# A change to a kernel

A Trainium2 kernel in Tile for eight cores. Each change is traced through the code before it is run; then its result is given, and at the end why.

## The reference

~~~python
import jax, jax.numpy as jnp
from jax import lax
import numpy as np
D_MODEL = 1024
BATCH = 1
SEQ = 512
DEPTH = 1
POOL_WINDOWS = (2, 4, 8, 16)
POOL_GROUPS = len(POOL_WINDOWS)
POOL_WIDTH = D_MODEL
POOL_GROUP = POOL_WIDTH // POOL_GROUPS
SGU_CHUNK = 128
SGU_WIDTH = D_MODEL
SGU_HEADS = 8
SGU_HEAD_DIM = SGU_WIDTH // SGU_HEADS
N_BRANCHES = 2
IN_WIDTH = POOL_WIDTH + 2 * SGU_WIDTH + N_BRANCHES * D_MODEL
D_FF = 2816
CONV_WIDTH = 3
PLE_DIM = 256
EPS = 1e-6
kernel_name = "hybrid_pool_sgu_convffn_ple"
def rmsnorm(x, g):
    xf = x.astype(jnp.float32)
    y = xf * lax.rsqrt(jnp.mean(xf * xf, axis=-1, keepdims=True) + EPS)
    return (y * g.astype(jnp.float32)).astype(x.dtype)
def pool_mixer(h, w_pool, pool_scale):
    T = h.shape[1]
    hf = h.astype(jnp.float32)
    c = jnp.cumsum(hf, axis=1)
    t = jnp.arange(T)
    outs = []
    for gi, w in enumerate(POOL_WINDOWS):
        sl = slice(gi * POOL_GROUP, (gi + 1) * POOL_GROUP)
        cg = c[..., sl]
        prev = jnp.pad(cg, ((0, 0), (w, 0), (0, 0)))[:, :T]
        cnt = jnp.minimum(t + 1, w).astype(jnp.float32)[None, :, None]
        outs.append((cg - prev) / cnt - hf[..., sl])
    pooled = jnp.stack(outs, axis=2).astype(h.dtype)
    y = jnp.einsum('btgc,gcd->btgd', pooled, w_pool)
    return y.reshape(h.shape) * pool_scale
def spatial_gating(z_uv, sgu_norm, w_spatial, b_spatial):
    B, T, _ = z_uv.shape
    z = jax.nn.gelu(z_uv, approximate=False)
    u, v = z[..., :SGU_WIDTH], z[..., SGU_WIDTH:]
    v = rmsnorm(v, sgu_norm)
    nc = T // SGU_CHUNK
    v = v.reshape(B, nc, SGU_CHUNK, SGU_HEADS, SGU_HEAD_DIM)
    mask = jnp.tril(jnp.ones((SGU_CHUNK, SGU_CHUNK), dtype=w_spatial.dtype))
    ws = w_spatial * mask[None]
    mixed = jnp.einsum('hts,bnshd->bnthd', ws, v)
    mixed = mixed + jnp.transpose(b_spatial)[None, None, :, :, None]
    return u * mixed.reshape(B, T, SGU_WIDTH)
def conv_ffn(h, w_up, conv_w, conv_b, w_down):
    T = h.shape[1]
    up = h @ w_up
    up_pad = jnp.pad(up, ((0, 0), (CONV_WIDTH - 1, 0), (0, 0)))
    conv = conv_b
    for k in range(CONV_WIDTH):
        conv = conv + conv_w[k] * up_pad[:, k:k + T]
    a, b = conv[..., :D_FF], conv[..., D_FF:]
    return (jax.nn.gelu(a, approximate=False) * b) @ w_down
def setup_float32(seed: int = 0) -> dict:
    key = jax.random.key(0)
    ks = jax.random.split(key, 24)
    f32 = jnp.float32
    L, D = DEPTH, D_MODEL
    def nrm(k, shape, scale):
        return jax.random.normal(k, shape, f32) * scale
    def gain(k, shape):
        return 1.0 + 0.05 * jax.random.normal(k, shape, f32)
    return {
        "x": nrm(ks[0], (BATCH, SEQ, D), 1.0),
        "p": nrm(ks[1], (DEPTH, BATCH, SEQ, PLE_DIM), 1.0),
        "mix_norm": gain(ks[2], (L, D)),
        "w_in": nrm(ks[3], (L, D, IN_WIDTH), D ** -0.5),
        "w_pool": nrm(ks[4], (L, POOL_GROUPS, POOL_GROUP, POOL_GROUP), POOL_GROUP ** -0.5),
        "pool_scale": gain(ks[5], (L, POOL_WIDTH)),
        "sgu_norm": gain(ks[6], (L, SGU_WIDTH)),
        "w_spatial": nrm(ks[7], (L, SGU_HEADS, SGU_CHUNK, SGU_CHUNK), 0.5 * SGU_CHUNK ** -0.5),
        "b_spatial": gain(ks[8], (L, SGU_HEADS, SGU_CHUNK)),
        "w_branch_a": nrm(ks[9], (L, POOL_WIDTH, D), POOL_WIDTH ** -0.5),
        "w_branch_b": nrm(ks[10], (L, SGU_WIDTH, D), SGU_WIDTH ** -0.5),
        "w_out": nrm(ks[11], (L, D, D), D ** -0.5),
        "ffn_norm": gain(ks[12], (L, D)),
        "w_up": nrm(ks[13], (L, D, 2 * D_FF), D ** -0.5),
        "conv_w": nrm(ks[14], (L, CONV_WIDTH, 2 * D_FF), CONV_WIDTH ** -0.5),
        "conv_b": nrm(ks[15], (L, 2 * D_FF), 0.02),
        "w_down": nrm(ks[16], (L, D_FF, D), D_FF ** -0.5),
        "ple_norm": gain(ks[17], (L, D)),
        "w_ple_gate": nrm(ks[18], (L, D, D), D ** -0.5),
        "w_ple": nrm(ks[19], (L, PLE_DIM, D), PLE_DIM ** -0.5),
        "final_norm": gain(ks[20], (D,)),
    }
def reference_float32(x, p, mix_norm, w_in, w_pool, pool_scale, sgu_norm, w_spatial, b_spatial,
              w_branch_a, w_branch_b, w_out, ffn_norm, w_up, conv_w, conv_b, w_down,
              ple_norm, w_ple_gate, w_ple, final_norm):
    o_uv = POOL_WIDTH
    o_gate = POOL_WIDTH + 2 * SGU_WIDTH
    for i in range(DEPTH):
        h = rmsnorm(x, mix_norm[i])
        z = h @ w_in[i]
        z_pool = z[..., :o_uv]
        z_uv = z[..., o_uv:o_gate]
        z_gate = z[..., o_gate:]
        y_a = pool_mixer(z_pool, w_pool[i], pool_scale[i]) @ w_branch_a[i]
        y_b = spatial_gating(z_uv, sgu_norm[i], w_spatial[i], b_spatial[i]) @ w_branch_b[i]
        gates = jax.nn.sigmoid(z_gate.astype(jnp.float32)).astype(x.dtype)
        g_a, g_b = gates[..., :D_MODEL], gates[..., D_MODEL:]
        x = x + (g_a * y_a + g_b * y_b) @ w_out[i]
        h = rmsnorm(x, ffn_norm[i])
        x = x + conv_ffn(h, w_up[i], conv_w[i], conv_b[i], w_down[i])
        gate = jax.nn.sigmoid((rmsnorm(x, ple_norm[i]) @ w_ple_gate[i]).astype(jnp.float32)).astype(x.dtype)
        x = x + gate * (p[i] @ w_ple[i])
    return rmsnorm(x, final_norm)
_drawn_inputs = setup_float32
def setup_float32(seed=0):
    import zlib
    import numpy as np
    out = dict(_drawn_inputs(seed))
    spreads = {}
    factors = {'sgu_norm': 22.593,
     'b_spatial': 3.796,
     'conv_b': 4.319,
     'ple_norm': 74.622,
     'pool_scale': 4.297,
     'ffn_norm': 3.277}
    for name, (base, spread) in spreads.items():
        noise = np.random.default_rng([zlib.crc32(name.encode()), seed]).standard_normal(out[name].shape)
        drawn = base * np.exp(spread * noise) if base else spread * noise
        out[name] = __import__('jax').numpy.asarray(drawn.astype(out[name].dtype))
    for name, factor in factors.items():
        out[name] = (out[name] * factor).astype(out[name].dtype)
    return out
def setup_inputs():
    return {k: jnp.asarray(v).astype(jnp.bfloat16) for k, v in setup_float32(0).items()}
def reference(**inputs):
    out = reference_float32(**{k: v.astype(jnp.float32) for k, v in inputs.items()})
    return jax.tree.map(lambda v: v.astype(jnp.bfloat16), out)
~~~

## The kernel

This version passes the check below.

~~~python
from contextlib import ExitStack
import numpy as np
import ml_dtypes
from concourse import mybir
import concourse.bass as bass
from concourse.libnrt import logical_to_physical_core_id, get_dma_mask_from_physical, PhysicalAddress
ALL = ("core_a", "core_b", "hbm")
def input_shard_spec():
    pair = ("core_a", "core_b")
    return {
        "x": (None, "hbm", None),
        "p": (None, None, ALL, None),
        "w_pool": (None, pair, None, None),
        "pool_scale": (None, pair),
        "sgu_norm": (None, pair),
        "w_spatial": (None, pair, None, None),
        "b_spatial": (None, pair, None),
        "w_branch_a": (None, None, "hbm"),
        "w_branch_b": (None, None, "hbm"),
        "w_out": (None, None, "hbm"),
        "w_down": (None, ALL, None),
    }
def core_tables():
    t = np.zeros((8, 128, 296), np.float32)
    for core in range(8):
        th = core % 2
        w = 2 << (core // 2)
        for n in range(2):
            for s in range(128):
                for o in range(128):
                    if 0 <= o - s < w:
                        t[core, s, n * 128 + o] = 1.0 / (min(o + 1, w) if n == 0 and th == 0 else w)
                t[core, s, n * 128 + s] -= 1.0
        for o in range(16):
            for s in range(128):
                if o + 128 - s < w:
                    t[core, s, 256 + o] = 1.0 / w
            for s in range(16):
                if th and o + 16 - s < w:
                    t[core, s, 272 + o] = 1.0 / w
        t[core, :, 288 + th::2] = 1.0
    return t.astype(ml_dtypes.bfloat16)
def kernel(tc, ins, outs):
    nc = tc.nc
    bf = mybir.dt.bfloat16
    f32 = mybir.dt.float32
    i32 = mybir.dt.int32
    AF = mybir.ActivationFunctionType
    OP = mybir.AluOpType
    AX = mybir.AxisListType
    G = [list(range(8))]
    ds = bass.ds
    EPS = 1e-6
    tab_d = nc.inline_tensor(core_tables(), name="core_tab")
    id_d = nc.inline_tensor(np.eye(128, dtype=ml_dtypes.bfloat16), name="ident_tab")
    with tc.sbuf_pool(name="sb", bufs=1) as sb, tc.psum_pool(name="ps", bufs=8) as ps, ExitStack() as stack:
        def T(shape, dt, name, tag=None, bufs=None):
            return sb.tile(shape, dt, name=name, tag=tag or name, bufs=bufs)
        def P(shape, dt, name):
            return ps.tile(shape, dt, name=name, tag="bank")
        xh = T([16, 1024], bf, "xh")
        xo = T([128, 512], bf, "xo")
        vall = T([128, 8, 2], f32, "vall")
        rab = T([128, 8, 4, 64], bf, "rab")
        grc = T([128, 8, 2, 64], bf, "grc")
        mp = [T([128, 2, 128], bf, "mp%d" % i) for i in range(2)]
        xall = [T([128, 8, 256], bf, "xall%d" % i) for i in range(2)]
        s1all = T([128, 8, 1], f32, "s1all")
        drcv = [T([128, 8, 2, 64], bf, "drcv%d" % i) for i in range(4)]
        oall = T([64, 8, 1024], bf, "oall")
        received = [xh, xo, vall, rab, grc, *mp, *xall, s1all, *drcv, oall]
        cc = stack.enter_context(tc.collective(replica_groups=G, shared_outs=[t[:] for t in received], sems=len(received)))
        sems = list(cc.sems)
        stack.enter_context(tc.manual_schedule())
        def arms():
            for arm in tc.SwitchCoreId([mybir.EngineType.Pool], n=512):
                lg = arm.logical
                def phys(rank):
                    return logical_to_physical_core_id((lg - lg % 8 + rank) % 128, arm.node_id_4, trn_type="TRN2")
                def send(out, in_, recv, to):
                    dst = phys(to)
                    mask = get_dma_mask_from_physical(arm.pa.phys, dst)
                    cc.remote_dma(out, in_, remote_sem=recv, pid=PhysicalAddress.from_phys(dst).pnc,
                                  routing_id=arm.pa.rid, dma_engine_mask=mask)
                    return bin(mask).count("1")
                total = sum(bin(get_dma_mask_from_physical(phys(q), phys(0))).count("1") for q in range(8))
                yield lg % 8, send, total
        def to_partner(out, in_):
            recv = sems.pop()
            for me, send, _ in arms():
                n = send(out, in_, recv, me ^ 1)
            return lambda: cc.wait_inc(recv, n, acquire=[out])
        def bcast(out, in_, **pattern):
            recv = sems.pop()
            inc = cc.remote_dma_broadcast_einops(out, in_, remote_sem=recv, **pattern)
            return lambda: cc.wait_inc(recv, inc, acquire=[out])
        def after(load, inst):
            tc.add_manual_dep(load.ins, inst.ins.name,
                              mybir.DependencyInfo(mybir.DependencyClass.Sync, mybir.DependencyReason.DATA),
                              reason="load order")
            return load
        xs = T([128, 2, 1024], bf, "xs")
        ident = T([128, 128], bf, "ident")
        mrow = T([8, 128], bf, "mrow")
        nc.scalar.dma_start(out=ident[:], in_=id_d[:, :])
        nc.sync.dma_start(out=xs[:, 0, :], in_=ins["x"][0, 0:128, :])
        nc.sync.dma_start(out=mrow[:], in_=ins["mix_norm"][0].rearrange("(k p) -> k p", p=128))
        nc.sync.dma_start(out=xs[:, 1, :], in_=ins["x"][0, 128:256, :])
        nc.scalar.preload_act_table(AF.Gelu)
        pid = nc.sync.partition_id()
        th = pid % 2
        tg = pid // 2
        wv = T([128, 8, 256], bf, "wv")
        wp = T([128, 8, 256], bf, "wp")
        wu = T([128, 8, 256], bf, "wu")
        wga = T([128, 8, 2, 128], bf, "wga")
        wgb = T([128, 8, 2, 128], bf, "wgb")
        w_in_v = ins["w_in"][0].rearrange("(k p) c -> p k c", p=128)
        w_gate_v = ins["w_in"][0].rearrange("(k p) (s h c) -> p k s h c", p=128, s=5, h=2)
        tab = T([128, 296], bf, "tab")
        wpool = T([128, 2, 256], bf, "wpool")
        crow = T([8, 352], bf, "crow")
        for w, off in ((wv, 2048), (wp, 0), (wu, 1024)):
            nc.sync.dma_start(out=w[:], in_=w_in_v[:, :, ds(off + tg * 256, 256)])
            if off == 2048:
                nc.sync.dma_start(out=tab[:], in_=tab_d[ds(pid, 1), :, :].rearrange("a p c -> p (a c)"))
        nc.sync.dma_start(out=crow[0:6, :], in_=ins["conv_w"][0].rearrange("k (h c) -> (k h) c", h=2)[:, ds(pid * 352, 352)])
        nc.sync.dma_start(out=crow[6:8, :], in_=ins["conv_b"][0].rearrange("(h c) -> h c", h=2)[:, ds(pid * 352, 352)])
        nc.sync.dma_start(out=wpool[:], in_=ins["w_pool"][0, 0].rearrange("(i p) c -> p i c", p=128))
        ws = T([128, 2, 128], bf, "ws")
        nc.gpsimd.dma_start(out=ws[:], in_=ins["w_spatial"][0].rearrange("h t s -> t h s"))
        bsp = T([128, 2, 128], bf, "bsp")
        nc.gpsimd.dma_start(out=bsp[:].rearrange("p h t -> p (h t)"),
                            in_=ins["b_spatial"][0].rearrange("(o h) t -> o (h t)", o=1).to_broadcast([128, 256]))
        tril = T([128, 128], bf, "tril")
        nc.gpsimd.memset(tril[:], 1.0)
        nc.gpsimd.affine_select(out=tril[:], in_=tril[:], compare_op=OP.is_ge, fill=0.0, base=0,
                                pattern=[[1, 128]], channel_multiplier=-1)
        recv = sems.pop()
        for me, send, _ in arms():
            g, a = me // 2, me % 2
            rows = xs[(g % 2) * 64:(g % 2) * 64 + 64, g // 2, :]
            n = send(xh[:], xs[112:128, 1, :], recv, me ^ 1)
            n += send(xo[a * 64:(a + 1) * 64, :], rows[:, (1 - a) * 512:(2 - a) * 512], recv, me ^ 1)
            n += send(xo[a * 64:(a + 1) * 64, :], rows[:, a * 512:(a + 1) * 512], recv, me)
        cc.wait_inc(recv, n, acquire=[xh[:], xo[:]])
        vrow = T([28, 128], bf, "vrow")
        for i, n in enumerate(("ffn_norm", "ple_norm", "final_norm")):
            src = ins[n]
            src = src[0, :] if len(src.shape) == 2 else src[:]
            nc.gpsimd.dma_start(out=vrow[i * 8:(i + 1) * 8, :], in_=src.rearrange("(k p) -> k p", p=128))
        for i, n in enumerate(("pool_scale", "sgu_norm")):
            nc.gpsimd.dma_start(out=vrow[24 + 2 * i:26 + 2 * i, :], in_=ins[n][0].rearrange("(k p) -> k p", p=128))
        ss = T([128, 2], f32, "ss")
        ssh = T([16, 1], f32, "ssh")
        ones = T([128, 128], bf, "ones")
        nc.vector.memset(ones[:], 1.0)
        onesf = T([128, 128], f32, "onesf")
        nc.vector.memset(onesf[:], 1.0)
        epst = T([128, 1], f32, "epst")
        nc.vector.memset(epst[:], EPS)
        def warm(n, w=128):
            q = P([128, 128], f32, "warm")
            for _ in range(n):
                nc.tensor.matmul(q[:, 0:w], lhsT=ones[:], rhs=ones[:, 0:w], start=True, stop=True)
        def rsqrt_steps(out, x, tag):
            sh = list(x.shape)
            a = T(sh, f32, tag + "_a")
            b = T(sh, f32, tag + "_b")
            v = nc.vector
            yield v.tensor_scalar(a[:].bitcast(i32), x[:].bitcast(i32), 1, None, op0=OP.logical_shift_right)
            yield v.tensor_scalar(out[:].bitcast(i32), a[:].bitcast(i32), -1.0, float(0x5F3759DF), op0=OP.mult, op1=OP.add)
            for _ in range(2):
                yield v.tensor_tensor(b[:], out[:], out[:], op=OP.mult)
                yield v.scalar_tensor_tensor(b[:], b[:], -0.5, x[:], op0=OP.mult, op1=OP.mult)
                yield v.scalar_tensor_tensor(out[:], b[:], 1.5, out[:], op0=OP.add, op1=OP.mult)
        def rsqrt(out, x, tag):
            for _ in rsqrt_steps(out, x, tag):
                pass
        warm(22)
        xT = T([128, 8, 272], bf, "xT")
        junk = T([128, 1024], bf, "junk")
        junk2 = T([128, 1024], bf, "junk2")
        KD = 5
        nc.vector.scalar_tensor_tensor(junk2[:], xs[:, 0, :], 1.0, xs[:, 0, :], op0=OP.mult, op1=OP.mult,
                                       accum_out=ss[:, 0:1])
        nc.scalar.activation(junk[:], xs[:, 1, :], AF.Square, accum_out=ss[:, 1:2])
        gmix = T([128, 8], f32, "gmix")
        for t in range(2):
            xp = P([128, 8, 128], bf, "xp")
            for k in range(8):
                nc.tensor.transpose(xp[:, k, :], xs[:, t, k * 128:(k + 1) * 128], ident[:])
            if t == 0:
                identf = T([128, 128], f32, "identf")
                nc.vector.tensor_copy(identf[:], ident[:])
                mps = P([128, 8], bf, "mps")
                nc.tensor.transpose(mps[:], mrow[:], ident[0:8, 0:8])
                nc.vector.tensor_copy(gmix[:], mps[:])
            nc.vector.tensor_tensor(xT[:, 0:KD, t * 128:(t + 1) * 128], xp[:, 0:KD, :],
                                    gmix[:, 0:KD].unsqueeze(2).to_broadcast([128, KD, 128]), op=OP.mult)
            for k in range(KD, 8):
                nc.scalar.activation(xT[:, k, t * 128:(t + 1) * 128], xp[:, k, :], AF.Copy, scale=gmix[:, k:k + 1])
        ms = T([128, 2], f32, "ms")
        nc.vector.tensor_scalar(ms[:], ss[:], 1.0 / 1024, EPS, op0=OP.mult, op1=OP.add)
        r = T([128, 2], f32, "r")
        rsqrt(r, ms, "r")
        def ztok(w, nm):
            q = [P([128, 256], f32, nm + str(t)) for t in range(2)]
            for t in range(2):
                for k in range(8):
                    nc.tensor.matmul(q[t][:], lhsT=xT[:, k, t * 128:(t + 1) * 128], rhs=w[:, k, :],
                                     start=(k == 0), stop=(k == 7))
            return q
        vg = T([128, 2, 256], bf, "vg")
        vss = T([128, 2], f32, "vss")
        dg = T([128, 4, 128], f32, "dg")
        vq = ztok(wv, "vq")
        for t in range(2):
            nc.vector.tensor_scalar(dg[:, t, :], identf[:], r[:, t:t + 1], None, op0=OP.mult)
        for t in range(2):
            gel = nc.scalar.activation(vg[:, t, :], vq[t][:], AF.Gelu, scale=r[:, t:t + 1])
            nc.vector.scalar_tensor_tensor(junk2[:, 0:256], vg[:, t, :], 1.0, vg[:, t, :], op0=OP.mult, op1=OP.mult,
                                           accum_out=vss[:, t:t + 1])
        vsnd = T([128, 8, 2], f32, "vsnd")
        nc.vector.tensor_tensor(vsnd[:], vss[:].unsqueeze(1).to_broadcast([128, 8, 2]),
                                tab[:, 288:296].unsqueeze(2).to_broadcast([128, 8, 2]), op=OP.mult)
        got_v = bcast(vall[:], vsnd[:], rearrange="R p S f -> S p R f")
        got_v()
        for i, w in enumerate((wga, wgb)):
            for h in range(2):
                ld = nc.sync.dma_start(out=w[:, :, h], in_=w_gate_v[:, :, 3 + i, h, ds(tg * 128, 128)])
                if i == h == 0:
                    after(ld, gel)
        w_ba = T([128, 8, 512], bf, "w_ba")
        w_bb = T([128, 8, 512], bf, "w_bb")
        def load_branch(n, w):
            v = ins[n][0].rearrange("(k p) c -> p k c", p=128)
            return [nc.sync.dma_start(out=w[:, h * 4:h * 4 + 4, :], in_=v[:, h * 4:h * 4 + 4, :]) for h in range(2)]
        load_branch("w_branch_a", w_ba)
        rbq = P([128, 256], f32, "rbq")
        for t in range(2):
            nc.tensor.matmul(rbq[:, t * 128:(t + 1) * 128], lhsT=onesf[:], rhs=dg[:, t, :], start=True, stop=True)
        rb = T([128, 256], f32, "rb")
        nc.scalar.activation(rb[:], rbq[:], AF.Copy)
        nc.scalar.activation(junk[0:16, :], xh[:], AF.Square, accum_out=ssh[:])
        def zc(w, nm, between=None):
            q = P([128, 2, 256], f32, nm)
            for j in range(2):
                for k in range(8):
                    nc.tensor.matmul(q[:, j, :], lhsT=w[:, k, j], rhs=xT[:, k, 0:256], start=(k == 0), stop=(k == 7))
                if j == 0 and between:
                    between()
            return q
        def scaled(q, nm):
            z = T([128, 2, 256], f32, nm + "_s", tag="zc", bufs=2)
            last = nc.vector.tensor_tensor(z[:], q[:], rb[:].unsqueeze(1).to_broadcast([128, 2, 256]), op=OP.mult)
            return z, last
        hp = P([128, 8, 16], bf, "hp")
        for k in range(8):
            nc.tensor.transpose(hp[:, k, :], xh[:, k * 128:(k + 1) * 128], ident[0:16, 0:16])
        nc.vector.tensor_tensor(xT[:, :, 256:272], hp[:], gmix[:].unsqueeze(2).to_broadcast([128, 8, 16]), op=OP.mult)
        zq = ztok(wp, "zq")
        uq = zc(wu[:].rearrange("p k (j c) -> p k j c", j=2), "uq")
        zhq = P([16, 256], f32, "zhq")
        for k in range(8):
            nc.tensor.matmul(zhq[:], lhsT=xT[:, k, 256:272], rhs=wp[:, k, :], start=(k == 0), stop=(k == 7))
        wsp = P([128, 2, 128], bf, "wsp")
        wsT = T([128, 2, 128], bf, "wsT")
        for j in range(2):
            nc.tensor.transpose(wsp[:, j, :], ws[:, j, :], ident[:])
        zpool = T([128, 2, 256], bf, "zpool")
        u = T([128, 2, 256], bf, "u")
        nc.vector.tensor_tensor(wsT[:], wsp[:], tril[:].unsqueeze(1).to_broadcast([128, 2, 128]), op=OP.mult)
        vsum = T([128, 2], f32, "vsum")
        msh = T([16, 1], f32, "msh")
        rv = T([128, 2], f32, "rv")
        rh = T([16, 1], f32, "rh")
        nc.vector.tensor_reduce(vsum[:], vall[:].rearrange("p r f -> p f r"), axis=AX.X, op=OP.add)
        nc.vector.tensor_scalar(msh[:], ssh[:], 1.0 / 1024, EPS, op0=OP.mult, op1=OP.add)
        nc.vector.tensor_scalar(vsum[:], vsum[:], 1.0 / 1024, EPS, op0=OP.mult, op1=OP.add)
        for i, _ in enumerate(zip(rsqrt_steps(rv, vsum, "rv"), rsqrt_steps(rh, msh, "rh"))):
            if i in (1, 4):
                nc.vector.tensor_scalar(zpool[:, i // 4, :], zq[i // 4][:], r[:, i // 4:i // 4 + 1], None, op0=OP.mult)
        vn = T([128, 2, 256], bf, "vn")
        for t in range(2):
            nc.vector.tensor_scalar(vn[:, t, :], vg[:, t, :], rv[:, t:t + 1], None, op0=OP.mult)
        uz, _ = scaled(uq, "uz")
        nc.scalar.activation(u[:], uz[:], AF.Gelu)
        sab = T([128, 8, 4, 64], bf, "sab")
        sabv = sab[:].rearrange("p (g h) x i -> p h x g i", h=2)
        mx = P([128, 2, 256], f32, "mx")
        for j in range(2):
            for n in range(2):
                nc.tensor.matmul(mx[:, j, n * 128:(n + 1) * 128], lhsT=vn[:, n, j * 128:(j + 1) * 128], rhs=wsT[:, j, :],
                                 start=True, stop=True)
        vps = P([128, 28], bf, "vps")
        nc.tensor.transpose(vps[:], vrow[:], ident[0:28, 0:28])
        vcol = T([128, 28], f32, "vcol")
        nc.scalar.activation(vcol[:], vps[:], AF.Copy)
        gffn, gple, gfin = (vcol[:, i * 8:i * 8 + 8] for i in range(3))
        zh = T([16, 256], bf, "zh")
        nc.vector.tensor_scalar(zh[:], zhq[:], rh[:, 0:1], None, op0=OP.mult)
        mxs = T([128, 2, 256], f32, "mxs")
        for j in range(2):
            nc.vector.scalar_tensor_tensor(
                mxs[:, j, :].rearrange("p (n t) -> p n t", n=2), mx[:, j, :].rearrange("p (n t) -> p n t", n=2),
                vcol[:, 26 + j:27 + j], bsp[:, j, :].unsqueeze(1).to_broadcast([128, 2, 128]), op0=OP.mult, op1=OP.add)
        nc.vector.tensor_tensor(sabv[:, 0, 2:4], mxs[:].rearrange("p j (g i) -> p j g i", i=64),
                                u[:].rearrange("p j (g i) -> p j g i", i=64), op=OP.mult)
        pT = P([128, 2, 256], f32, "pT")
        pTs = T([128, 2, 256], bf, "pTs")
        for j in range(2):
            c = slice(j * 128, (j + 1) * 128)
            nc.tensor.matmul(pT[:, j, 0:128], lhsT=zpool[:, 0, c], rhs=tab[:, 0:128], start=True, stop=False)
            nc.tensor.matmul(pT[:, j, 0:16], lhsT=zh[:, c], rhs=tab[0:16, 272:288], start=False, stop=True)
            nc.tensor.matmul(pT[:, j, 128:256], lhsT=zpool[:, 1, c], rhs=tab[:, 128:256], start=True, stop=False)
            nc.tensor.matmul(pT[:, j, 128:144], lhsT=zpool[:, 0, c], rhs=tab[:, 256:272], start=False, stop=True)
        nc.scalar.activation(pTs[:], pT[:], AF.Copy)
        gout = T([128, 8, 2, 64], bf, "gout")
        goutv = gout[:].rearrange("p (g h) k i -> p k h g i", h=2)
        aq = P([128, 2, 256], f32, "aq")
        def pool_mm():
            for j in range(2):
                for i in range(2):
                    nc.tensor.matmul(aq[:, j, :], lhsT=wpool[:, i, j * 128:(j + 1) * 128], rhs=pTs[:, i, :],
                                     start=(i == 0), stop=(i == 1))
        gaq = zc(wga, "gaq", pool_mm)
        aev = [nc.scalar.activation(sabv[:, 0, j], aq[:, j, :].rearrange("p (g i) -> p g i", i=64), AF.Copy,
                                    scale=vcol[:, 24 + j:25 + j]) for j in range(2)]
        nc.vector.tensor_copy(sabv[:, 1], sabv[:, 0])
        after(load_branch("w_branch_b", w_bb)[0], aev[1])
        bcast(rab[:], sab[:], rearrange="R p S x i -> S p R x i")()
        gaz, _ = scaled(gaq, "gaz")
        nc.scalar.activation(goutv[:, 0], gaz[:].rearrange("p h (g i) -> p h g i", i=64), AF.Tanh, scale=0.5)
        gbq = zc(wgb, "gbq")
        gbz, _ = scaled(gbq, "gbz")
        gb_done = nc.scalar.activation(goutv[:, 1], gbz[:].rearrange("p h (g i) -> p h g i", i=64), AF.Tanh, scale=0.5)
        bcast(grc[:], gout[:], rearrange="R p S k i -> S p R k i")()
        w_o = T([128, 8, 512], bf, "w_o")
        for i, h in enumerate((th, 1 - th)):
            ld = nc.sync.dma_start(out=w_o[:, i * 4:i * 4 + 4, :],
                                   in_=ins["w_out"][0, ds(h * 512, 512), :].rearrange("(k p) c -> p k c", p=128))
            if i == 0:
                after(ld, gb_done)
        xop = P([128, 4, 128], bf, "xop")
        for k in range(4):
            nc.tensor.transpose(xop[:, k, :], xo[:, k * 128:(k + 1) * 128], ident[:])
        xoT = T([128, 4, 128], bf, "xoT")
        nc.vector.tensor_copy(xoT[:], xop[:])
        rabv = rab[:].rearrange("p (q a) x i -> p q x a i", a=2)
        def branch(w, br, nm):
            q = P([128, 4, 128], f32, nm)
            for kh in range(2):
                for n in range(4):
                    for k in range(kh * 4, kh * 4 + 4):
                        nc.tensor.matmul(q[:, n, :], lhsT=w[:, k, n * 128:(n + 1) * 128],
                                         rhs=rabv[:, k // 2, br * 2 + k % 2], start=(kh == n == k == 0), stop=(n == 3 and k == 7))
            return q
        cps = P([128, 3, 8], bf, "cps")
        for j in range(3):
            n = 128 if j < 2 else 96
            nc.tensor.transpose(cps[0:n, j, :], crow[:, j * 128:j * 128 + n], ident[0:8, 0:8])
        cv = T([128, 3, 8], f32, "cv")
        nc.scalar.activation(cv[:, 0:2, :], cps[:, 0:2, :], AF.Copy)
        nc.scalar.activation(cv[0:96, 2, :], cps[0:96, 2, :], AF.Copy)
        dgc = T([96, 2, 3, 96], bf, "dgc")
        for s in range(2):
            for tap in range(3):
                nc.scalar.activation(dgc[:, s, tap, :], ident[0:96, 0:96], AF.Copy,
                                     scale=cv[0:96, 2, 2 * tap + s:2 * tap + s + 1])
        gk = grc[:].rearrange("p (q a) k i -> p q k a i", a=2)
        def v4(x):
            return x.rearrange("p q (a i) -> p q a i", a=2)
        w_up = T([128, 2, 2, 2, 2, 352], bf, "w_up")
        upv = ins["w_up"][0].rearrange("(h i j p) (s c) -> p i h j s c", p=128, h=2, i=2, s=2)
        def load_up(i, h, gate=None):
            for j in range(2):
                ld = nc.sync.dma_start(out=w_up[:, i, h, j], in_=upv[:, i, h, j, :, ds(pid * 352, 352)])
                if j == 0 and gate is not None:
                    after(ld, gate)
        def fold_norm(i, h, j, eng):
            k = h * 4 + i * 2 + j
            if eng is nc.scalar:
                eng.activation(w_up[:, i, h, j], w_up[:, i, h, j], AF.Copy, scale=gffn[:, k:k + 1])
            else:
                eng.tensor_scalar(w_up[:, i, h, j], w_up[:, i, h, j], gffn[:, k:k + 1], None, op0=OP.mult)
        load_up(0, 0)
        load_up(0, 1)
        ya = branch(w_ba, 0, "ya")
        yb = branch(w_bb, 1, "yb")
        ma = T([128, 4, 128], f32, "ma")
        nc.vector.scalar_tensor_tensor(v4(ma[:]), gk[:, :, 0], 1.0, v4(ya[:]), op0=OP.add, op1=OP.mult)
        mb = T([128, 4, 128], f32, "mb")
        mo = [T([128, 2, 128], bf, "mo%d" % i) for i in range(2)]
        for i in range(2):
            s = slice(2 * i, 2 * i + 2)
            nc.vector.scalar_tensor_tensor(v4(mb[:, s, :]), gk[:, s, 1], 1.0, v4(yb[:, s, :]), op0=OP.add, op1=OP.mult)
            mo_done = nc.vector.tensor_tensor(mo[i][:], ma[:, s, :], mb[:, s, :], op=OP.add)
            to_partner(mp[i][:], mo[i][:])()
        load_up(1, 0, mo_done)
        oq = [P([128, 2, 128], f32, "oq%d" % i) for i in range(2)]
        x1 = [T([128, 2, 128], bf, "x1_%d" % i) for i in range(2)]
        sq1 = T([128, 4, 128], bf, "sq1")
        def out_mm(i, ks):
            for k in ks:
                src = (mo if k < 4 else mp)[(k % 4) // 2]
                for n in range(2):
                    c = (i * 2 + n) * 128
                    nc.tensor.matmul(oq[i][:, n, :], lhsT=w_o[:, k, c:c + 128], rhs=src[:, k % 2, :],
                                     start=(k == n == 0), stop=(n == 1 and k == 7))
        for i in range(2):
            out_mm(i, range(4))
        for h in range(2):
            for j in range(2):
                fold_norm(0, h, j, nc.scalar)
        for i in range(2):
            out_mm(i, range(4, 8))
            x1i = nc.vector.scalar_tensor_tensor(x1[i][:], oq[i][:], 0.5, xoT[:, 2 * i:2 * i + 2, :], op0=OP.mult, op1=OP.add)
            nc.scalar.activation(sq1[:, 2 * i:2 * i + 2, :], x1[i][:], AF.Square)
            bcast(xall[i][:], x1[i][:].rearrange("p j t -> p (j t)"), repeat="R p f -> S p R f")()
            if i:
                load_up(1, 1, x1i)
        st1 = P([128, 1], f32, "st1")
        for k in range(4):
            nc.tensor.matmul(st1[:], lhsT=sq1[:, k, :], rhs=ones[:, 0:1], start=(k == 0), stop=(k == 3))
        s1 = T([128, 1], f32, "s1")
        nc.vector.tensor_scalar(s1[:], st1[:], 1.0 / 1024, EPS / 2, op0=OP.mult, op1=OP.add)
        bcast(s1all[:], s1[:], repeat="R p f -> S p R f")()
        pm = T([64, 256], bf, "pm")
        nc.sync.dma_start(out=pm[:], in_=ins["p"][0, 0])
        w_dn = T([128, 3, 1024], bf, "w_dn")
        nc.sync.dma_start(out=w_dn[:, 0:2, :], in_=ins["w_down"][0, 0:256, :].rearrange("(k p) c -> p k c", p=128))
        nc.sync.dma_start(out=w_dn[0:96, 2, :], in_=ins["w_down"][0, 256:352, :])
        xres = T([128, 8, 64], bf, "xres")
        for i in range(2):
            for h in range(2):
                nc.sync.dma_start(
                    out=xres[:, h * 4 + i * 2:h * 4 + i * 2 + 2, :],
                    in_=xall[i][:, ds((pid % 4) * 2 + h, 1), :].rearrange("p o (j t) -> p (o j) t", j=2)[:, :, ds((pid // 4) * 64, 64)])
        w_ple = T([128, 2, 1024], bf, "w_ple")
        nc.sync.dma_start(out=w_ple[:], in_=ins["w_ple"][0].rearrange("(k p) c -> p k c", p=128))
        w_g = T([128, 8, 1024], bf, "w_g")
        gv = ins["w_ple_gate"][0].rearrange("(k p) c -> p k c", p=128)
        for h in range(2):
            nc.sync.dma_start(out=w_g[:, :, h * 512:(h + 1) * 512], in_=gv[:, :, h * 512:(h + 1) * 512])
        for h in range(2):
            fold_norm(1, h, 0, nc.scalar)
            fold_norm(1, h, 1, nc.vector)
        def up_mm(q, j, s, i):
            n = 128 if j < 2 else 96
            for h in range(2):
                for jj in range(2):
                    nc.tensor.matmul(q[0:n].rearrange("p (a g i) -> p a g i", a=2, g=4),
                                     lhsT=w_up[:, i, h, jj, s, j * 128:j * 128 + n],
                                     rhs=xall[i][:].rearrange("p (g h) (j a i) -> p h j a g i", h=2, j=2, a=2)[:, h, jj],
                                     start=(i == h == jj == 0), stop=(i == h == jj == 1))
        uq = {(j, s): P([128, 512], f32, "uq%d%d" % (j, s)) for j in range(2) for s in range(2)}
        warm(20)
        for s in range(2):
            up_mm(uq[0, s], 0, s, 0)
        for s in range(2):
            up_mm(uq[0, s], 0, s, 1)
        for s in range(2):
            up_mm(uq[1, s], 1, s, 0)
        ms1 = T([128, 4], f32, "ms1")
        sv = s1all[:].rearrange("p (g h) f -> p g (h f)", h=2)
        nc.vector.tensor_tensor(ms1[:], sv[:, :, 0], sv[:, :, 1], op=OP.add)
        r1 = T([128, 4], f32, "r1")
        rsqrt(r1, ms1, "r1")
        nc.vector.tensor_tensor(dg[:], identf[:].unsqueeze(1).to_broadcast([128, 4, 128]),
                                r1[:].unsqueeze(2).to_broadcast([128, 4, 128]), op=OP.mult)
        r1q = P([128, 2, 4, 64], f32, "r1q")
        for g in range(4):
            nc.tensor.matmul(r1q[:, :, g, :], lhsT=onesf[:], rhs=dg[:, g, :], start=True, stop=True)
        r1b = T([128, 512], f32, "r1b")
        nc.scalar.activation(r1b[:], r1q[:].rearrange("p a g i -> p (a g i)"), AF.Copy)
        fT = T([128, 3, 512], bf, "fT")
        tiles = [(j, s) for j in range(3) for s in range(2)]
        ups, cs, gs = {}, {}, {}
        def rows(i):
            return 128 if tiles[i][0] < 2 else 96
        def scale_up(i, q):
            n = rows(i)
            ups[i] = sb.tile([128, 512], f32, name="up", bufs=3)
            nc.vector.tensor_tensor(ups[i][0:n], q[0:n], r1b[0:n], op=OP.mult)
        def tap2(i):
            n, (j, s) = rows(i), tiles[i]
            cs[i] = sb.tile([128, 512], f32, name="c", bufs=3)
            nc.scalar.activation(cs[i][0:n], ups[i][0:n], AF.Identity, scale=cv[0:n, j, 4 + s:5 + s], bias=cv[0:n, j, 6 + s:7 + s])
        def taps(i):
            n, (j, s) = rows(i), tiles[i]
            for tap, d in ((2, 1), (0, 2)):
                nc.vector.scalar_tensor_tensor(cs[i][0:n, d:], ups[i][0:n, 0:512 - d], cv[0:n, j, tap + s:tap + s + 1],
                                               cs[i][0:n, d:], op0=OP.mult, op1=OP.add)
        upb = T([128, 2, 514], bf, "upb")
        nc.vector.memset(upb[:, :, 0:2], 0.0)
        def diag_taps(s):
            q = P([128, 512], f32, "cq%d" % s)
            for tap in range(3):
                nc.tensor.matmul(q[0:96], lhsT=dgc[:, s, tap, :], rhs=upb[0:96, s, tap:tap + 512],
                                 start=(tap == 0), stop=(tap == 2))
            return q
        def gelu(i):
            gs[i] = sb.tile([128, 512], f32, name="g", bufs=2)
            nc.scalar.activation(gs[i][0:rows(i)], cs[i][0:rows(i)], AF.Gelu)
        def product(i, eng):
            n, j = rows(i), tiles[i][0]
            eng.tensor_tensor(fT[0:n, j, :], gs[i - 1][0:n], cs[i][0:n], op=OP.mult)
        for i in (2, 3):
            up_mm(uq[tiles[i]], *tiles[i], 1)
        for i in (4, 5):
            uq[tiles[i]] = P([128, 512], f32, "uq%d" % i)
            up_mm(uq[tiles[i]], *tiles[i], 0)
            up_mm(uq[tiles[i]], *tiles[i], 1)
        for i in range(4):
            scale_up(i, uq[tiles[i]])
            tap2(i)
            if i:
                taps(i - 1)
                if i % 2:
                    gelu(i - 1)
                else:
                    product(i - 1, nc.gpsimd)
        nc.vector.tensor_tensor(upb[0:96, 0, 2:], uq[2, 0][0:96], r1b[0:96], op=OP.mult)
        taps(3)
        product(3, nc.gpsimd)
        nc.vector.tensor_tensor(upb[0:96, 1, 2:], uq[2, 1][0:96], r1b[0:96], op=OP.mult)
        ca = diag_taps(0)
        gs[4] = sb.tile([128, 512], f32, name="g", bufs=2)
        nc.scalar.activation(gs[4][0:96], ca[0:96], AF.Gelu, bias=cv[0:96, 2, 6:7])
        ppp = P([128, 2, 64], bf, "ppp")
        for k in range(2):
            nc.tensor.transpose(ppp[:, k, :], pm[:, k * 128:(k + 1) * 128], ident[0:64, 0:64])
        ppT = T([128, 2, 64], bf, "ppT")
        nc.scalar.activation(ppT[:], ppp[:], AF.Copy)
        plq = P([128, 8, 64], f32, "plq")
        for n in range(8):
            for k in range(2):
                nc.tensor.matmul(plq[:, n, :], lhsT=w_ple[:, k, n * 128:(n + 1) * 128], rhs=ppT[:, k, :],
                                 start=(k == 0), stop=(k == 1))
        tail = T([128, 4, 8, 64], f32, "tail", tag="w_bb")
        pl, gz, gt, x3 = (tail[:, i] for i in range(4))
        nc.scalar.activation(pl[:], plq[:], AF.Copy, scale=0.5)
        def bc(g, i=0, n=8):
            return g[:, i:i + n].unsqueeze(2).to_broadcast([128, n, 64])
        HV = (slice(0, 4), slice(4, 8))
        dsnds = T([128, 4, 8, 2, 64], bf, "dsnd", tag="w_ba")
        sq2 = T([128, 8, 64], bf, "sq2")
        h3 = T([128, 8, 64], bf, "h3")
        dq = {}
        def down(c, js):
            for j in js:
                n = 128 if j < 2 else 96
                nc.tensor.matmul(dq[c][:], lhsT=w_dn[0:n, j, c * 128:(c + 1) * 128], rhs=fT[0:n, j, :],
                                 start=(j == 0), stop=(j == 2))
        ND = 5
        for c in range(ND):
            dq[c] = P([128, 512], f32, "dn")
            down(c, (0, 1))
            if c == 1:
                cb = diag_taps(1)
                nc.vector.scalar_tensor_tensor(fT[0:96, 2, :], cb[0:96], cv[0:96, 2, 7:8], gs[4][0:96], op0=OP.add, op1=OP.mult)
        for c in range(8):
            if c >= ND:
                dq[c] = P([128, 512], f32, "dn")
            down(c, (2,) if c < ND else (0, 1, 2))
            src = dq[c][:].rearrange("p (s t) -> p s t", s=8)
            if c % 2:
                nc.vector.tensor_copy(dsnds[:, c // 2, :, c % 2, :], src)
                bcast(drcv[c // 2][:], dsnds[:, c // 2], rearrange="R p S c t -> S p R c t")()
            else:
                nc.scalar.activation(dsnds[:, c // 2, :, c % 2, :], src, AF.Copy)
        nc.scalar.preload_act_table(AF.Sqrt)
        x2 = [P([128, 2, 64], f32, "x2_%d" % i) for i in range(4)]
        gq = [P([128, 4, 64], f32, "gq%d" % i) for i in range(2)]
        st2 = P([128, 64], f32, "st2")
        def gate_mm(ks):
            for n in range(8):
                for k in ks:
                    nc.tensor.matmul(gq[n // 4][:, n % 4, :], lhsT=w_g[:, k, n * 128:(n + 1) * 128], rhs=h3[:, k, :],
                                     start=(n % 4 == k == 0), stop=(n % 4 == 3 and k == 7))
        for i in range(4):
            c = slice(2 * i, 2 * i + 2)
            nc.tensor.matmul(x2[i][:], lhsT=ident[:], rhs=xres[:, c, :], start=True, stop=False)
            for rr in range(8):
                nc.tensor.matmul(x2[i][:], lhsT=ident[:], rhs=drcv[i][:, rr], start=False, stop=(rr == 7))
            nc.vector.tensor_tensor(h3[:, c, :], x2[i][:], bc(gple, 2 * i, 2), op=OP.mult)
            nc.scalar.activation(sq2[:, c, :], x2[i][:], AF.Square)
            if i == 2:
                gate_mm(range(2))
        gate_mm(range(2, 6))
        gate_mm((6, 7))
        for k in range(8):
            nc.tensor.matmul(st2[:], lhsT=ones[:], rhs=sq2[:, k, :], start=(k == 0), stop=(k == 7))
        sd2 = T([128, 64], f32, "sd2")
        nc.scalar.activation(sd2[:], st2[:], AF.Sqrt, scale=1.0 / 1024, bias=epst[:])
        nc.scalar.preload_act_table(AF.Tanh)
        rs2 = T([128, 64], f32, "rs2")
        nc.vector.reciprocal(rs2[:], sd2[:])
        x3g = T([128, 8, 64], bf, "x3g")
        sq3 = T([128, 8, 64], bf, "sq3")
        for i in range(2):
            nc.vector.tensor_tensor(gz[:, HV[i], :], gq[i][:], rs2[:].unsqueeze(1).to_broadcast([128, 4, 64]), op=OP.mult)
            nc.scalar.activation(gt[:, HV[i], :], gz[:, HV[i], :], AF.Tanh, scale=0.5)
        nc.scalar.preload_act_table(AF.Sqrt)
        for i in range(2):
            nc.vector.scalar_tensor_tensor(x3[:, HV[i], :], gt[:, HV[i], :], 1.0, pl[:, HV[i], :], op0=OP.add, op1=OP.mult)
            for c in (2 * i, 2 * i + 1):
                cs_ = slice(2 * c, 2 * c + 2)
                nc.vector.tensor_tensor(x3[:, cs_, :], x3[:, cs_, :], x2[c][:], op=OP.add)
            nc.scalar.activation(sq3[:, HV[i], :], x3[:, HV[i], :], AF.Square)
            nc.gpsimd.tensor_tensor(x3g[:, HV[i], :], x3[:, HV[i], :], bc(gfin, 4 * i, 4), op=OP.mult)
        st3 = P([64, 1], f32, "st3")
        for k in range(8):
            nc.tensor.matmul(st3[:], lhsT=sq3[:, k, :], rhs=ones[:, 0:1], start=(k == 0), stop=(k == 7))
        sd3 = T([64, 1], f32, "sd3")
        nc.scalar.activation(sd3[:], st3[:], AF.Sqrt, scale=1.0 / 1024, bias=epst[0:64])
        rs3 = T([64, 1], f32, "rs3")
        nc.vector.reciprocal(rs3[:], sd3[:])
        os_ = T([64, 1024], bf, "os_")
        ops = []
        for i in range(2):
            q = P([64, 4, 128], bf, "op%d" % i)
            for k in range(4):
                nc.tensor.transpose(q[:, k, :], x3g[:, i * 4 + k, :], ident[:])
            ops.append(q[:].rearrange("p k c -> p (k c)"))
        nc.vector.tensor_scalar(os_[:, 0:512], ops[0], rs3[:, 0:1], None, op0=OP.mult)
        nc.scalar.activation(os_[:, 512:1024], ops[1], AF.Copy, scale=rs3[:, 0:1])
        recv = sems.pop()
        for me, send, total in arms():
            send(oall[:, me, :], os_[:], recv, 0)
            if me == 0:
                cc.wait_inc(recv, total, acquire=[oall[:]])
        with tc.If(pid == 0):
            nc.sync.dma_start(out=outs[0][0].rearrange("(r p) c -> p r c", p=64), in_=oall[:])
~~~

## The check

Each version is built for the chip and then run in the instruction-level simulator with its race detector on. The run must end, and the outputs must be finite and agree with the reference within bounds. A version can fail by a data race, a semaphore race, a deadlock, NaN or inf, wrong values, a read of memory that it has not written, or a refusal by the build. The simulator fills memory that was never written with NaN and refuses most reads of bytes that still belong to an earlier tile. Tile gives a tile its slot at its first write; tiles of one tag take their slots in the order in which the code first writes them, while other ready work may be reordered; a deadlock over slots is found when the kernel is built.

## Change 1, to the kernel above

~~~diff
--- before.py
+++ after.py
@@ -219,13 +219,14 @@
             nc.vector.tensor_scalar(dg[:, t, :], identf[:], r[:, t:t + 1], None, op0=OP.mult)
         for t in range(2):
             gel = nc.scalar.activation(vg[:, t, :], vq[t][:], AF.Gelu, scale=r[:, t:t + 1])
-            nc.vector.scalar_tensor_tensor(junk2[:, 0:256], vg[:, t, :], 1.0, vg[:, t, :], op0=OP.mult, op1=OP.mult,
+            nc.vector.scalar_tensor_tensor(junk2[:, t * 256:t * 256 + 256], vg[:, t, :], 1.0, vg[:, t, :], op0=OP.mult, op1=OP.mult,
                                            accum_out=vss[:, t:t + 1])
         vsnd = T([128, 8, 2], f32, "vsnd")
         nc.vector.tensor_tensor(vsnd[:], vss[:].unsqueeze(1).to_broadcast([128, 8, 2]),
                                 tab[:, 288:296].unsqueeze(2).to_broadcast([128, 8, 2]), op=OP.mult)
         got_v = bcast(vall[:], vsnd[:], rearrange="R p S f -> S p R f")
         got_v()
+        nc.gpsimd.memset(oall[:], 0.0)
         for i, w in enumerate((wga, wgb)):
             for h in range(2):
                 ld = nc.sync.dma_start(out=w[:, :, h], in_=w_gate_v[:, :, 3 + i, h, ds(tg * 128, 128)])
@@ -259,18 +260,18 @@
         for k in range(8):
             nc.tensor.transpose(hp[:, k, :], xh[:, k * 128:(k + 1) * 128], ident[0:16, 0:16])
         nc.vector.tensor_tensor(xT[:, :, 256:272], hp[:], gmix[:].unsqueeze(2).to_broadcast([128, 8, 16]), op=OP.mult)
-        zq = ztok(wp, "zq")
-        uq = zc(wu[:].rearrange("p k (j c) -> p k j c", j=2), "uq")
-        zhq = P([16, 256], f32, "zhq")
-        for k in range(8):
-            nc.tensor.matmul(zhq[:], lhsT=xT[:, k, 256:272], rhs=wp[:, k, :], start=(k == 0), stop=(k == 7))
         wsp = P([128, 2, 128], bf, "wsp")
         wsT = T([128, 2, 128], bf, "wsT")
         for j in range(2):
             nc.tensor.transpose(wsp[:, j, :], ws[:, j, :], ident[:])
+        nc.vector.tensor_tensor(wsT[:], wsp[:], tril[:].unsqueeze(1).to_broadcast([128, 2, 128]), op=OP.mult)
+        zq = ztok(wp, "zq")
+        zhq = P([16, 256], f32, "zhq")
+        for k in range(8):
+            nc.tensor.matmul(zhq[:], lhsT=xT[:, k, 256:272], rhs=wp[:, k, :], start=(k == 0), stop=(k == 7))
+        uq = zc(wu[:].rearrange("p k (j c) -> p k j c", j=2), "uq")
         zpool = T([128, 2, 256], bf, "zpool")
         u = T([128, 2, 256], bf, "u")
-        nc.vector.tensor_tensor(wsT[:], wsp[:], tril[:].unsqueeze(1).to_broadcast([128, 2, 128]), op=OP.mult)
         vsum = T([128, 2], f32, "vsum")
         msh = T([16, 1], f32, "msh")
         rv = T([128, 2], f32, "rv")
@@ -384,8 +385,6 @@
                 eng.activation(w_up[:, i, h, j], w_up[:, i, h, j], AF.Copy, scale=gffn[:, k:k + 1])
             else:
                 eng.tensor_scalar(w_up[:, i, h, j], w_up[:, i, h, j], gffn[:, k:k + 1], None, op0=OP.mult)
-        load_up(0, 0)
-        load_up(0, 1)
         ya = branch(w_ba, 0, "ya")
         yb = branch(w_bb, 1, "yb")
         ma = T([128, 4, 128], f32, "ma")
@@ -394,10 +393,11 @@
         mo = [T([128, 2, 128], bf, "mo%d" % i) for i in range(2)]
         for i in range(2):
             s = slice(2 * i, 2 * i + 2)
-            nc.vector.scalar_tensor_tensor(v4(mb[:, s, :]), gk[:, s, 1], 1.0, v4(yb[:, s, :]), op0=OP.add, op1=OP.mult)
-            mo_done = nc.vector.tensor_tensor(mo[i][:], ma[:, s, :], mb[:, s, :], op=OP.add)
+            mb_done = nc.vector.scalar_tensor_tensor(v4(mb[:, s, :]), gk[:, s, 1], 1.0, v4(yb[:, s, :]), op0=OP.add, op1=OP.mult)
+            nc.vector.tensor_tensor(mo[i][:], ma[:, s, :], mb[:, s, :], op=OP.add)
             to_partner(mp[i][:], mo[i][:])()
-        load_up(1, 0, mo_done)
+        load_up(0, 0, mb_done)
+        load_up(0, 1)
         oq = [P([128, 2, 128], f32, "oq%d" % i) for i in range(2)]
         x1 = [T([128, 2, 128], bf, "x1_%d" % i) for i in range(2)]
         sq1 = T([128, 4, 128], bf, "sq1")
@@ -418,8 +418,7 @@
             x1i = nc.vector.scalar_tensor_tensor(x1[i][:], oq[i][:], 0.5, xoT[:, 2 * i:2 * i + 2, :], op0=OP.mult, op1=OP.add)
             nc.scalar.activation(sq1[:, 2 * i:2 * i + 2, :], x1[i][:], AF.Square)
             bcast(xall[i][:], x1[i][:].rearrange("p j t -> p (j t)"), repeat="R p f -> S p R f")()
-            if i:
-                load_up(1, 1, x1i)
+            load_up(1, i, x1i)
         st1 = P([128, 1], f32, "st1")
         for k in range(4):
             nc.tensor.matmul(st1[:], lhsT=sq1[:, k, :], rhs=ones[:, 0:1], start=(k == 0), stop=(k == 3))
@@ -445,7 +444,6 @@
             nc.sync.dma_start(out=w_g[:, :, h * 512:(h + 1) * 512], in_=gv[:, :, h * 512:(h + 1) * 512])
         for h in range(2):
             fold_norm(1, h, 0, nc.scalar)
-            fold_norm(1, h, 1, nc.vector)
         def up_mm(q, j, s, i):
             n = 128 if j < 2 else 96
             for h in range(2):
@@ -455,13 +453,12 @@
                                      rhs=xall[i][:].rearrange("p (g h) (j a i) -> p h j a g i", h=2, j=2, a=2)[:, h, jj],
                                      start=(i == h == jj == 0), stop=(i == h == jj == 1))
         uq = {(j, s): P([128, 512], f32, "uq%d%d" % (j, s)) for j in range(2) for s in range(2)}
-        warm(20)
-        for s in range(2):
-            up_mm(uq[0, s], 0, s, 0)
+        warm(8)
+        for i in range(2):
+            for s in range(2):
+                up_mm(uq[i, s], i, s, 0)
         for s in range(2):
             up_mm(uq[0, s], 0, s, 1)
-        for s in range(2):
-            up_mm(uq[1, s], 1, s, 0)
         ms1 = T([128, 4], f32, "ms1")
         sv = s1all[:].rearrange("p (g h) f -> p g (h f)", h=2)
         nc.vector.tensor_tensor(ms1[:], sv[:, :, 0], sv[:, :, 1], op=OP.add)
@@ -469,6 +466,8 @@
         rsqrt(r1, ms1, "r1")
         nc.vector.tensor_tensor(dg[:], identf[:].unsqueeze(1).to_broadcast([128, 4, 128]),
                                 r1[:].unsqueeze(2).to_broadcast([128, 4, 128]), op=OP.mult)
+        for h in range(2):
+            fold_norm(1, h, 1, nc.vector)
         r1q = P([128, 2, 4, 64], f32, "r1q")
         for g in range(4):
             nc.tensor.matmul(r1q[:, :, g, :], lhsT=onesf[:], rhs=dg[:, g, :], start=True, stop=True)
@@ -589,9 +588,9 @@
             if i == 2:
                 gate_mm(range(2))
         gate_mm(range(2, 6))
-        gate_mm((6, 7))
         for k in range(8):
             nc.tensor.matmul(st2[:], lhsT=ones[:], rhs=sq2[:, k, :], start=(k == 0), stop=(k == 7))
+        gate_mm((6, 7))
         sd2 = T([128, 64], f32, "sd2")
         nc.scalar.activation(sd2[:], st2[:], AF.Sqrt, scale=1.0 / 1024, bias=epst[:])
         nc.scalar.preload_act_table(AF.Tanh)
@@ -631,5 +630,4 @@
             send(oall[:, me, :], os_[:], recv, 0)
             if me == 0:
                 cc.wait_inc(recv, total, acquire=[oall[:]])
-        with tc.If(pid == 0):
-            nc.sync.dma_start(out=outs[0][0].rearrange("(r p) c -> p r c", p=64), in_=oall[:])
+        nc.sync.dma_start(out=outs[0][0].rearrange("(r p) c -> p r c", p=64), in_=oall[:])
~~~

### Trace

1. The diff in order.
   - (a) `junk2[:, t * 256:t * 256 + 256]` replaces one fixed slice as the scratch of the `vss` sums.
   - (b) `nc.gpsimd.memset(oall[:], 0.0)` is added after `got_v()`, on every core; `oall` is a receive buffer of [64, 8, 1024] bf16.
   - (c) The `wsp` transposes and the `wsT` product move ahead of `zq`; `zhq` moves ahead of `uq`. Tag `bank`, 8 slots.
   - (d) `load_up(0, 0)` and `load_up(0, 1)` move behind the `mo` loop and are gated on `mb_done`; `load_up(1, i, x1i)` replaces the two former loads of half 1.
   - (e) `fold_norm(1, h, 1, nc.vector)` leaves its place beside the scalar folds and reappears after the `dg` product.
   - (f) `warm(20)` becomes `warm(8)`, and the first three `up_mm` groups are reordered.
   - (g) The `st2` matmuls move ahead of `gate_mm((6, 7))`.
   - (h) The `tc.If(pid == 0)` around the output DMA is removed.

2. (a) For t=0 the slice is 0:256 and for t=1 it is 256:512; `junk2` has 1024 columns. Nobody reads it. The sums go to `vss[:, t:t + 1]` as before. Closed.

3. (b) The memset writes bytes that seven remote cores later write on core 0. Could a remote row land before the zero fill ends?
   - The senders issue `send(oall[:, me, :], os_[:], recv, 0)`. `os_` depends on `x2`, which sums `drcv[i][:, rr]` for rr 0..7, so core 0's own broadcast must have arrived.
   - That broadcast carries `dsnds`, from `down`, which reads `fT[0:n, j, :]` written by `product(1, nc.gpsimd)` and `product(3, nc.gpsimd)` on core 0's Pool, after the memset.
   - TensorE must wait for the completion of those products. The Trainium skill gives GpSimd as a strict FIFO for each Q7 core, with completion only when all eight cores are done. Each core does its share of the memset before its share of the product, so product completion implies memset completion.
   - The chain memset, product, `down`, `drcv`, `os_`, send therefore orders the two writes. Memset on SBUF is a legal GpSimd operation.

4. (c) The transposes read `ws` and `ident`, loaded earlier; the product reads `wsp` and `tril`, whose Pool writes come earlier in the code.
   - Bank order is now `hp`, `wsp`, `zq0`, `zq1`, `zhq`, `uq`, `mx`.
   - Does an allocation wait on a reader that sits behind it? Before `mx` the tiles whose readers may be pending are `zq0`, `zq1`, `zhq` and `uq`. `zhq` is read by `zh` after `mx` and `vps`, but holds only one of eight slots.
   - The vector order is `xT[:, :, 256:272]`, `wsT`, then the norms; `wsT` needs TensorE work issued just before it and `tril`, whose Pool writes come earlier in the code. No cycle.

5. (d) `mb_done` is bound in both loop trips, so the gate is the trip i=1 instruction.
   - That instruction needs `grc`, `yb` and thus `w_bb`, whose load is ahead on the sync queue. The sync queue does not block something it later depends on.
   - `x1i` for i=0 depends on `w_o`, `mo`, `mp` and `xoT`; `load_up(1, 0, x1i)` waits on it, and trip i=1 gives `load_up(1, 1, x1i)`.
   - The removed name `mo_done` has no other reader.
   - All four pieces are still loaded. `w_up[:, 0]` is loaded before `fold_norm(0, h, j, nc.scalar)` in the code, and `w_up[:, 1]` before `fold_norm(1, h, 0, nc.scalar)`. Closed.

6. (e) with (f): does each `up_mm` still read folded weights? `fold_norm(i, h, j, eng)` rewrites `w_up[:, i, h, j]` in place, multiplied by `gffn[:, k:k + 1]` with `k = h * 4 + i * 2 + j`. The new code order runs:
   - `fold_norm(1, h, 0, nc.scalar)` for h = 0, 1: k = 2 and 6 folded.
   - `up_mm(uq[i, s], i, s, 0)` for (0,0), (0,1), (1,0), (1,1): reads `w_up[:, 0]` only, folded by the four scalar folds between the `out_mm` halves.
   - `up_mm(uq[0, s], 0, s, 1)` for s = 0, 1: its loops are h in 0..1 and jj in 0..1, with `lhsT=w_up[:, i, h, jj, s, ...]` at i=1. So jj=1 reads `w_up[:, 1, 0, 1]` and `w_up[:, 1, 1, 1]`, that is k = 3 and 7.
   - `ms1`, `rsqrt(r1, ms1, "r1")`, the `dg` product, and only then `fold_norm(1, h, 1, nc.vector)`.

   The two `up_mm` calls thus precede the fold of k = 3 and 7. Dependencies follow the order in the code: the matmul read depends on the DMA write, and the later fold becomes a write after read that waits for the matmuls. No schedule gives these matmuls the folded bytes. Nothing races and nothing is unwritten; the weights are simply raw.

7. Is another factor supplied later for `uq[0, s]`? `scale_up` multiplies by `r1b`, which holds only the per-token norm. `x1` and `xall` carry no gain. No later line applies `gffn`. The calls for tiles 2 and 3 and for 4 and 5 with i=1 come after the fold and are right, so only j=0 is hit.

8. How large is the error? `ffn_norm` is a gain near 1 multiplied by 3.277.
   - For tiles (0,0) and (0,1), 2 of 8 K-blocks enter at about 1/3.277 of their weight, losing about 0.69 of their amplitude. These blocks carry a quarter of the variance, so the error is about 0.69 × 0.5 = 0.35 of the rms of `up`.
   - This reaches 128 of every core's 352 channels, in both the gelu side and the product side, on all eight cores.
   - The feed-forward sum enters `x2` next to the residual, then `gple` (about 75) drives the gate close to saturation, so some gate decisions move too. This is far beyond bf16 rounding, and stays finite.

9. (f) banks: the first-write order stays `warm`, `uq00`, `uq01`, `uq10`, `uq11`, and the `start`/`stop` flags follow i=0 first and i=1 last for each tile. Closed.

10. (g) `st2` reads `sq2` for all eight blocks, written in the preceding loop. `x2` (four banks), `gq` (two) and `st2` make seven banks; `gate_mm((6, 7))` continues an open group in `gq`, not in the bank of `st2`. Closed.

11. (h) Cores 1..7 now store `oall`, which on them holds the memset zeros, so no unwritten bytes are read. On core 0, `cc.wait_inc(recv, total, acquire=[oall[:]])` still precedes the store. Whether `outs[0]` is one tensor per core is not printed; nothing rests on it here.

12. Weighing: the missing gain of step 6 is certain on every schedule. The new access that looked most exposed, the memset on `oall`, is ordered by the chain in step 3. The output store without its guard is open only in an unseen allocation. The run is expected to end, with finite outputs that are off because `up_mm(uq[0, s], 0, s, 1)` uses `w_up` blocks k = 3 and 7 before their fold.

Verdict before the run: it gives wrong values (chance of passing: 4 in 100).

### Result

The version gave wrong values.

~~~text
AssertionError: relative error 2.688846e-01 > 2e-2
assert 0.268884593403629 < 0.02
~~~

## Trying a fix

Step 6 found it: `up_mm(uq[0, s], 0, s, 1)` reads blocks k = 3 and 7 before `fold_norm(1, h, 1, nc.vector)`, giving relative error 2.688846e-01 against the bound 2e-2. Those two calls must follow the fold; moving them leaves the fold behind `dg`, as the change intends.

~~~diff
--- before.py
+++ after.py
@@ -458,6 +458,4 @@
             for s in range(2):
                 up_mm(uq[i, s], i, s, 0)
-        for s in range(2):
-            up_mm(uq[0, s], 0, s, 1)
         ms1 = T([128, 4], f32, "ms1")
         sv = s1all[:].rearrange("p (g h) f -> p g (h f)", h=2)
@@ -506,5 +504,5 @@
             n, j = rows(i), tiles[i][0]
             eng.tensor_tensor(fT[0:n, j, :], gs[i - 1][0:n], cs[i][0:n], op=OP.mult)
-        for i in (2, 3):
+        for i in range(4):
             up_mm(uq[tiles[i]], *tiles[i], 1)
         for i in (4, 5):
~~~

`tiles[0]` to `tiles[3]` are exactly the four open `uq` tiles, so each gets its second half once, after all folds and before `scale_up`. Each keeps its own bank, and `r1q` reuses one whose readers stand earlier, so eight slots still suffice. What remains is the unguarded output store and the zero fill of `oall`: an overwritten output would likely show a larger error than the one seen, so a pass is expected. Chance of passing: 92 in 100.

The patched version passed the check.

The run confirms that reissuing the two calls behind the vector folds cures the wrong values in the simulator; the patched version was not run on a chip. The patch keeps the fold behind the `dg` product and adds no wait elsewhere. It gives up issuing the second half of `uq[0, s]` ahead of the `r1` chain. Placing only the vector folds before those calls would also mend it, at the cost of that part of the change. The other hunks passed together and are not proven singly.

## Why change 1 failed

Tile takes dependencies in code order, so a read gets the bytes of the writes that stand before it, and an in-place rewrite that stands later waits for that read. The rule comes from the trace and the code. Before the change the vector folds stood right after the scalar ones, ahead of every `up_mm`. A chip would compute the same wrong sums, because the program itself orders the matmuls before the fold.

The trace in hindsight. Steps 6 and 7 decided it, and both hold.

The estimate in step 8 recounts: 1 − 1/3.277 is 0.69, and two of eight blocks give 0.69 × 0.5 = 0.35 of the rms of `up`. That is an estimate for the affected channels rather than for the output.

The bank order listed in step 4 holds: `ztok` takes two banks for `zq`, and `zc` takes one for `uq`.

The `oall` memset of step 3 and the unguarded store of step 11 both stay in the patched version, which passed the simulator's check.

To carry over. When an in-place rewrite, such as a scaling of weights, is moved in a Tile kernel, list every instruction that reads those bytes, with its loop indices, and check that each one that needs the new value still follows the rewrite in code order.
